# A change to a kernel

A Trainium2 kernel in raw Bass. Each change is traced through the code before it is run; then its result is given, and at the end why.

## The inputs

From the reference program:

~~~python
D_MODEL = 1024
BATCH = 1
SEQ = 256
DEPTH = 2
MLA_HEADS = 6
MLA_NOPE = 64
MLA_ROPE = 32
MLA_V = 64
MLA_Q_RANK = 256
MLA_KV_RANK = 128
ATTN_Q_BLOCK = 128
RET_HEADS = 5
RET_DK = 64
RET_DV = 64
RET_CHUNK = 128
MOBA_HEADS = 5
MOBA_DH = 64
MOBA_BLOCK = 256
MOBA_TOPK = 3
MOBA_Q_CHUNK = 64
ROPE_THETA = 10000.0
LN_EPS = 1e-5
RMS_EPS = 1e-6
D_FF = 2816
N_EXPERTS = 8
TOP_K = 2
D_FF_EXPERT = 3584
DN_ALPHA = (2 * DEPTH) ** 0.25
DN_BETA = (8 * DEPTH) ** -0.25
W_MLA_OUT = MLA_HEADS * MLA_V
W_RET_OUT = RET_HEADS * RET_DV
W_MOBA_OUT = MOBA_HEADS * MOBA_DH
MIX_WIDTH = W_MLA_OUT + W_RET_OUT + W_MOBA_OUT
IN_SIZES = (MLA_Q_RANK, MLA_KV_RANK, MLA_ROPE,
            RET_HEADS * RET_DK, RET_HEADS * RET_DK, RET_HEADS * RET_DV, RET_HEADS * RET_DV,
            MOBA_HEADS * MOBA_DH, MOBA_HEADS * MOBA_DH, MOBA_HEADS * MOBA_DH)
D_IN = sum(IN_SIZES)
N_DENSE = (DEPTH + 1) // 2
N_MOE = DEPTH // 2
DEPTH_2 = 1
N_MEM = 256
D_MIX = D_MODEL
D_SGU = D_MIX // 2
def setup_inputs(seed=0):
    out = dict(first_inputs(seed))
    for name, value in second_inputs(seed + 1).items():
        if name != "x":
            out[name + "_2"] = value
    return out
def setup_inputs(seed=0):
    import zlib
    import numpy as np
    out = dict(_drawn_inputs(seed))
    spreads = {}
    factors = {'q_norm_g': 8.0,
     'kv_norm_g': 4.52,
     'beta_mla': 5.297,
     'beta_moba': 7.538,
     'ffn1_norm_2': 6.266,
     'mix_norm_2': 3.067,
     'sgu_ln_g_2': 8.0,
     'sgu_ln_b_2': 8.0,
     'out_norm_a_2': 5.529,
     'out_norm_b_2': 5.196,
     'cross_norm_2': 8.0,
     'mem_norm_2': 8.0,
     'ffn2_norm_2': 8.0,
     'final_norm_2': 2.755}
    for name, (base, spread) in spreads.items():
        noise = np.random.default_rng([zlib.crc32(name.encode()), seed]).standard_normal(out[name].shape)
        drawn = base * np.exp(spread * noise) if base else spread * noise
        out[name] = __import__('jax').numpy.asarray(drawn.astype(out[name].dtype))
    for name, factor in factors.items():
        out[name] = (out[name] * factor).astype(out[name].dtype)
    return out
~~~

## The kernel

This version passes the check below. Parts that the changes do not touch are left out, as marked.

~~~python
from contextlib import ExitStack
from math import lcm
import numpy as np
import concourse.bass as bass
from concourse import mybir
ALU = mybir.AluOpType
ACT = mybir.ActivationFunctionType
F32 = mybir.dt.float32
F32R = mybir.dt.float32r
I32 = mybir.dt.int32
AX = mybir.AxisListType.X
P = 128
T = 2
S = T * P
D = 1024
KD = D // P
CW = 2048
RAW = 6
SPLIT = 3
LEAD = SPLIT - 1
FU = 256
UNROLL = lcm(RAW, SPLIT, 3) // 3
LB = 3 * UNROLL
# ... lines 24 to 29 left out
RET_H = MOBA_H = 5
# ... lines 31 to 35 left out
C_ROPE, C_PAIR, W_PAIR, C_RG = 384, 416, 384, 2336
O_RET, O_MOBA = 384, 704
D_FF, D_FFE, NE = 2816, 3584, 8
ROUTER = 2 * KD * NE
# ... lines 40 to 52 stand in the diff
PAIR_OF = {head: (p, s) for p, pair in enumerate(PAIRS) for s, head in enumerate(pair)}
# ... lines 54 to 119 left out
NCHUNK = len(WIDTH)
# ... lines 121 to 165 left out
class Chunk:
    def __init__(self, base, it=0):
        self.raw = base % RAW
        self.split = base % SPLIT
        self.width = WIDTH[base]
        self.base = base
        self.n = base + LB * it
        self.landed = 16 * (base // RAW + 1) + (16 * (LB // RAW)) * it
# ... lines 174 to 180 left out
def program(nc, stream, x_in, mem_in, pos_in, consts, route_in, cols_in, rows_in, ws_in, blank_in, out):
    with ExitStack() as ctx:
# ... lines 183 to 185 left out
        def sem(name):
            if name not in sems:
                sems[name] = ctx.enter_context(nc.semaphore(name))
            return sems[name]
# ... lines 190 to 210 left out
        xth = sb("xth", [P, KD, S], F32R)
        xtl = sb("xtl", [P, KD, S], F32R)
        with nc.sbuf_tensor("mem_t", [P, 2, KD, S], F32R) as mem_t:
# ... lines 214 to 220 left out
        qkt = sb("qkt", [P, 2, 512])
# ... lines 222 to 244 left out
        lg = sb("lg", [P, 8, T, NE])
# ... lines 246 to 248 left out
        order = sb("order", [P, NE], I32)
# ... lines 250 to 256 left out
        ps = [ctx.enter_context(nc.psum_tensor(f"ps{b}", [P, 512], F32)) for b in range(8)]
# ... lines 258 to 263 left out
        sg = prob[:, :, 0:FU]
        hs = probt[:, :, 0:FU]
# ... lines 266 to 273 left out
        onehot = hflat[:, a + 4 * P:a + 6 * P].rearrange("p (t s) -> p t s", t=T)
# ... lines 275 to 281 stand in the diff
        kt = cst[:, 0:2 * D].rearrange("p (k s) -> p k s", k=KD)
        mem_rows = [tile[:, :, :, :].rearrange("p t h d -> p (t h d)")[:, 0:D] for tile in (kc, qc)]
        mem_hi, mem_lo = mem_t[:, 0], mem_t[:, 1]
# ... lines 285 to 294 left out
        def pair_columns(p, part, slot=0, heads=2):
            a = C_PAIR + W_PAIR * p + 2 * HD * part + HD * slot
            return slice(a, a + HD * heads)
        landed = [sem(f"landed{n}") for n in range(RAW)]
# ... lines 299 to 304 stand in the diff
        block = ctx.enter_context(nc.Block())
        @block.sync
        def _(sp):
            def load(c, row=None):
                if not (isinstance(c.n, int) and c.n < RAW):
                    sp.wait_ge(lo_done, c.n - RAW + 1)
                src = stream[c.n if row is None else row, :, 0:c.width]
# ... lines 312 to 334 stand in the diff
            sp.dma_start(ident, consts[:, CONST_AT["ident"][0]:CONST_AT["ident"][1]]).then_inc(sem("ident_in"), 16)
            sp.dma_start(bc[:, 1, :], rows_in[1, :].partition_broadcast(P)).then_inc(sem("rows1"), 16)
# ... lines 337 to 351 left out
                sp.wait_ge(sem("final"), t + 1)
# ... lines 353 to 355 left out
        def _(pool):
# ... lines 357 to 403 left out
                    pool.wait_ge(sem("mem_lo"), 4)
# ... lines 405 to 408 left out
            def exchange_rows():
                def offset(n, t, c):
                    return bass.IndirectOffsetOnAxis(ap=rowi[:, n, t, c:c + 1], axis=0)
                def load(e):
                    if e > 1:
                        pool.wait_ge(sem("e_ga"), 2 * e)
                    pool.dma_start(xs, slot_rows[e * P:(e + 1) * P, :]).then_inc(sem("xs_in"), 16)
                def store(e):
                    pool.wait_ge(sem("e_oa"), e + 2)
                    pool.wait_ge(sem("e_od"), e + 2)
                    pool.dma_start(sum_rows[e * P:(e + 1) * P, :], r[:, e % 2, :]).then_inc(sem("y_out"), 16)
                    pool.wait_ge(sem("y_out"), 16 * (e + 1))
                    pool.sem_inc(sem("y_kept"), 1)
# ... lines 422 to 424 left out
                for t in range(T):
# ... lines 426 to 436 stand in the diff
                        pool.indirect_dma_start(yrow[:, t, c, :], None, sum_rows, offset(1, t, c)).then_inc(
# ... lines 438 to 474 left out
        def _(pe):
            def mm3(o, ah, al, bh, bl, start, stop):
                pe.matmul(o, ah, bh, start=start, stop=False, skip_group_check=True)
                pe.matmul(o, ah, bl, start=False, stop=False, skip_group_check=True)
                return pe.matmul(o, al, bh, start=False, stop=stop, skip_group_check=True)
# ... lines 480 to 596 left out
            def ffn(name, units, ready=None, after=None):
# ... lines 598 to 647 left out
                                m.then_inc(sem(f"{('first', 'last')[t]}_half_{name}"), 1)
# ... lines 649 to 652 left out
                def turn(u):
                    pe.wait_ge(*at(name, "hu", 2 * u + 2))
                    for t in range(T):
                        for k in range(2):
                            m = pe.transpose(ps[2][:, k * S + t * P:k * S + (t + 1) * P], hs[:, t, k * P:(k + 1) * P], ident)
                    m.then_inc(unit_sem(name, "ut"), 1)
                def unit(u, base, it, first):
                    gate_up(Chunk(base, it), Chunk(base + 1, it))
                    down(Chunk(base + 2, it), u - 1, first, False)
                    turn(u)
# ... lines 663 to 692 left out
                straight = 4 if after else 0
# ... lines 694 to 704 left out
            def experts():
                first_chunk = AT["f1"]
                def gather_first(g):
# ... lines 708 to 711 left out
                    m.then_inc(sem("e_ga"), 1)
# ... lines 713 to 722 stand in the diff
                            pe.wait_ge(sem("e_gx"), j + 1)
                        wh = whi[:, c.split, :].rearrange("p (k n) -> p k n", k=4)
# ... lines 725 to 731 stand in the diff
# ... lines 732 to 743 left out
                def down(c, u, q, first, last, final=False, halves=range(2)):
# ... lines 745 to 758 left out
                def turn(u):
                    pe.wait_ge(sem("e_h"), u + 1)
                    for k in range(2):
                        m = pe.transpose(ps[1][:, k * P:(k + 1) * P], hs[:, 0, k * P:(k + 1) * P], ident)
                    m.then_inc(sem("e_ut"), 1)
                def turn_gates():
                    pe.wait_ge(sem("rt_gated"), 1)
                    pe.wait_ge(sem("e_gx"), 3)
# ... lines 767 to 769 left out
                def scatter_last(t):
                    for n in range(2):
                        if t == 0:
# ... lines 773 to 834 stand in the diff
# ... lines 835 to 881 left out
                def outputs(n):
                    pt = probt[:, n % 2, :]
                    pe.wait_ge(*at("dil", "pt", n + 1))
                    if n >= 2:
                        pe.wait_ge(*at("dil", "o", n - 1))
                    col = C_PAIR2 + W_PAIR2 * (n // 2) + 2 * P + HD * (n % 2)
                    v = [h[:, t, col:col + HD] for t in range(T)]
                    o = ps[B_O + n % 2]
                    pe.matmul(o[:, 0:HD], pt[:, 0:P], v[0], start=True, stop=True)
                    pe.matmul(o[:, HD:2 * HD], pt[:, P:2 * P], v[0], start=True, stop=False)
                    pe.matmul(o[:, HD:2 * HD], pt[:, 2 * P:3 * P], v[1], start=False, stop=True).then_inc(sem("od"), 1)
# ... lines 893 to 904 left out
                    pe.wait_ge(sem("mem_lo"), b)
# ... lines 906 to 1218 left out
                    pe.sem_inc(sem("e_ga"), 2 * NE)
# ... lines 1220 to 1316 left out
        def _(act):
# ... lines 1318 to 1323 left out
            def hi(c):
                act.wait_ge(landed[c.raw], c.landed)
                if not (isinstance(c.n, int) and c.n < SPLIT):
                    act.wait_ge(used, c.n - SPLIT + 1)
                act.activation(whi[:, c.split, 0:c.width], raw[:, c.raw, 0:c.width], ACT.Copy).then_inc(hi_done, 1)
            def hi_half(c, n):
                if n == 0:
                    act.wait_ge(landed[c.raw], c.landed)
                    act.wait_ge(used, c.n - SPLIT + 1)
                cut = slice(CW // 2 * n, CW // 2 * (n + 1))
                m = act.activation(whi[:, c.split, cut], raw[:, c.raw, cut], ACT.Copy)
                if n == 1:
                    m.then_inc(hi_done, 1)
# ... lines 1337 to 1349 left out
                                       scale=cols[:, gain + k:gain + k + 1]).then_inc(sem("xh"), 1)
# ... lines 1351 to 1356 left out
                                       ACT.Copy).then_inc(sem("xh"), 1)
# ... lines 1358 to 1360 left out
                                       scale=cols[:, gain + k:gain + k + 1]).then_inc(sem("xh"), 1)
# ... lines 1362 to 1373 left out
                                   ps[X_TURNS[t][b]][:, :].rearrange("p (k s) -> p k s", k=4), ACT.Copy).then_inc(sem("xh"), 1)
# ... lines 1375 to 1414 left out
            def ffn(name, units, scaled=None, aside=None, after=None):
# ... lines 1416 to 1424 left out
                                       scale=rstd[:, t:t + 1] if scaled else 1.0).then_inc(unit_sem(name, "sg"), 1)
# ... lines 1426 to 1443 left out
                straight = 4 if after else 0
# ... lines 1445 to 1451 left out
                for u in range(2 + straight + loops * UNROLL, units):
                    unit(u, first_chunk + 3 * u - 1, 0, 3, last=u == units - 1)
# ... lines 1454 to 1462 stand in the diff
                    act.wait_ge(*done)
                    if e in FEW:
                        act.activation(r[0:SLOTS_FEW, q, 0:512], ps[2 + 4 * q][SLOTS_FEW:P, :], ACT.Copy).then_inc(sem("e_fold"), 1)
# ... lines 1466 to 1531 stand in the diff
                for n, done in ((0, (sem("e_first_half"), 1)), (1, (used, first_chunk + 3 * U_MOE))):
                    act.wait_ge(*done)
                    act.activation(r[:, 1, n * 512:(n + 1) * 512], ps[6 + n][:, :], ACT.Copy).then_inc(sem("e_oa"), 1)
# ... lines 1535 to 1584 left out
                                       scale=cols[:, COLS[f"mix{l}"] + k:COLS[f"mix{l}"] + k + 1]).then_inc(sem("xh"), 1)
# ... lines 1586 to 1654 left out
                m.then_inc(sem("mem_hi"), 1)
# ... lines 1656 to 1685 left out
                        act.sem_inc(sem("e_oa"), NE + 1)
# ... lines 1687 to 1770 left out
        def _(dve):
# ... lines 1772 to 1787 left out
            def lo_half(c, n):
                if n == 0:
                    dve.wait_ge(hi_done, c.n + 1)
                cut = slice(CW // 2 * n, CW // 2 * (n + 1))
                m = dve.tensor_tensor(wlo[:, c.split, cut], raw[:, c.raw, cut], f32(whi[:, c.split, cut]), ALU.subtract)
                if n == 1:
                    m.then_inc(lo_done, 1)
# ... lines 1795 to 1908 left out
            def evac(stage, g, t, dst, width, bank, scale=None):
# ... lines 1910 to 1914 left out
# ... lines 1915 to 1921 stand in the diff
                            lo(Chunk(n + j, it))
# ... lines 1923 to 1929 stand in the diff
                                                         in1=ps[banks[t]][:, FU:2 * FU], op0=ALU.mult, op1=ALU.mult)
# ... lines 1931 to 1935 left out
                    if last:
                        for t in range(T):
                            dve.wait_ge(*at(name, "hh", u + 1 + t))
                            dve.tensor_tensor(htl[:, 0:2, t * P:(t + 1) * P], ps[2 + t][:, 0:S].rearrange("p (k s) -> p k s", k=2),
                                              f32(hth[:, 0:2, t * P:(t + 1) * P]), ALU.subtract).then_inc(unit_sem(name, "ht"), 1)
                        return
                    dve.wait_ge(*at(name, "hh", u + 1))
                    dve.tensor_tensor(htl[:, 0:2, :], ps[2][:, :].rearrange("p (k s) -> p k s", k=2),
                                      f32(hth[:, 0:2, :]), ALU.subtract).then_inc(unit_sem(name, "ht"), 1)
# ... lines 1945 to 1965 stand in the diff
                link(dve.scalar_tensor_tensor(out=r[:, t, :], in0=r[:, t, :], scalar=mv[:, t, 0:1], in1=bc[:, 0, :],
                                              op0=ALU.subtract, op1=ALU.mult))
# ... lines 1968 to 1992 left out
            def split_last(t):
                for k in range(KD):
# ... lines 1995 to 1997 left out
                    dve.scalar_tensor_tensor(out=xtl[:, k, cut], in0=ps[TURN_BANKS[k % 4]][:, (k // 4) * S + t * P:(k // 4) * S + (t + 1) * P],
                                             scalar=cols[:, gain:gain + 1], in1=f32(xth[:, k, cut]), op0=ALU.mult,
# ... lines 2000 to 2010 stand in the diff
                    if e in FEW:
                        dve.wait_ge(sem("e_fold"), FEW.index(e) + 1)
                        dve.tensor_tensor(r[0:SLOTS_FEW, q, 0:512], ps[2 + 4 * q][0:SLOTS_FEW, :], r[0:SLOTS_FEW, q, 0:512], ALU.add)
                        dve.wait_ge(sem("e_oa"), e + 2)
                        dve.tensor_tensor(r[0:SLOTS_FEW, q, 512:D], ps[3 + 4 * q][0:SLOTS_FEW, :], r[0:SLOTS_FEW, q, 512:D],
                                          ALU.add).then_inc(sem("e_od"), 1)
                        return
                    dve.tensor_copy(r[:, q, 512:D], ps[3 + 4 * q][:, :]).then_inc(sem("e_od"), 1)
# ... lines 2019 to 2023 left out
                def add_first(t, n):
                    dve.wait_ge(sem("yg_in"), 16 * 2 * T)
                    dve.wait_ge(sem("x_scaled"), t + 1)
                    cut = slice(512 * n, 512 * n + 512)
                    dve.scalar_tensor_tensor(out=yrow[:, t, 0, cut], in0=yrow[:, t, 0, cut], scalar=share[:, t, 0:1],
                                             in1=x[:, t, cut], op0=ALU.mult, op1=ALU.add).then_inc(sem("y_mixed"), 1)
                def add_second(t, n):
                    dve.wait_ge(sem("y_mixed"), 2 * t + n + 1)
# ... lines 2032 to 2062 stand in the diff
                    if few:
                        dve.tensor_tensor(hth[:, 0:2, SLOTS_FEW:P], turned[:, :, 0:SLOTS_FEW],
                                          f32(hth[:, 0:2, 0:SLOTS_FEW]), ALU.subtract).then_inc(sem("e_ht"), 1)
                    else:
# ... lines 2067 to 2104 stand in the diff
                m.then_inc(sem("rt_one"), 1)
                dve.sem_inc(sem("e_od"), 1)
                advance(first_chunk)
                order_of_experts()
# ... lines 2109 to 2121 stand in the diff
                first_of_last_norm(scattered)
# ... lines 2123 to 2127 left out
            def order_of_experts():
# ... lines 2129 to 2131 left out
                mine = counts[:, 0].unsqueeze(2).to_broadcast([P, NE, NE])
# ... lines 2133 to 2171 left out
            def share_of_choice(c):
                ends = ends_of_choices()
                link(dve.tensor_tensor(lg[:, 7], lg[:, 2], ends[:, :, c].unsqueeze(2).to_broadcast([P, T, NE]), ALU.is_equal))
                link(dve.tensor_tensor(lg[:, 7], lg[:, 7], lg[:, 5], ALU.mult))
                link(dve.tensor_tensor(lg[:, 7], lg[:, 7], stays.unsqueeze(1).to_broadcast([P, T, NE]), ALU.mult))
                link(dve.tensor_reduce(share[:, :, c], lg[:, 7], AX, ALU.add))
# ... lines 2178 to 2383 left out
                dve.wait_ge(sem("mem_hi"), b + 1)
# ... lines 2385 to 2388 left out
                m.then_inc(sem("mem_lo"), 1)
# ... lines 2390 to 2397 left out
            for l in range(DEPTH):
# ... lines 2399 to 2408 left out
                if l == 1:
# ... lines 2410 to 2428 left out
                    with dve.Else():
                        dve.sem_inc(sem("e_od"), NE + 1)
# ... lines 2431 to 2436 left out
                        for c in range(2):
# ... lines 2438 to 2445 stand in the diff
                        advance(AT["f2"] + LEAD - 1)
                        dve.wait_ge(used, AT["f1"] + 3 * U_MOE)
# ... lines 2448 to 2587 left out
                                         op0=ALU.mult, op1=ALU.mult).then_inc(sem("final"), 1)
# ... lines 2589 to 2626 left out
def lay_out_stream(a):
    big = np.zeros((NCHUNK, P, CW), np.float32)
# ... lines 2629 to 2642 left out
        units = gate.shape[0] * gate.shape[2] // FU
        per = units // gate.shape[0]
        first_chunk = AT[name]
# ... lines 2646 to 2654 left out
    first = np.cumsum([0, 256, 128, 32] + [320] * 7)
# ... lines 2656 to 2658 left out
    order = [np.arange(C_PAIR)]
    for pair in PAIRS:
        order += [head_columns(f"{kind} {part}", n) for part in "qkv" for kind, n in pair]
    order = np.concatenate(order + [head_columns("gate", n) for n in range(RET_H)])
# ... lines 2663 to 2680 left out
    for n, at_column, cut in ((AT["o1"] + 4, KEYS_AT, slice(0, 256)), (AT["router"], ROUTER, slice(256, 512))):
# ... lines 2682 to 2687 left out
    for e in range(NE):
        n = AT["f1"] + 3 * U_E * e
        for u in range(U_E):
            cut = slice(u * FU, (u + 1) * FU)
            gu = np.concatenate([a[f"exp_w_{part}"][0, e, :, cut].reshape(KD, P, FU) for part in ("gate", "up")], axis=2)
# ... lines 2693 to 2699 stand in the diff
# ... lines 2700 to 2747 left out
~~~

## The check

Each version is built for the chip and then run in the instruction-level simulator with its race detector on. The run must end, and the outputs must be finite and agree with the reference within bounds. A version can fail by a data race, a semaphore race, a deadlock, NaN or inf, wrong values, a read of memory that it has not written, or a refusal by the build. The simulator fills memory that was never written with NaN and refuses most reads of bytes that still belong to an earlier tile.

## Change 1, to the kernel above

~~~diff
--- before.py
+++ after.py
@@ -40,13 +40,25 @@
 U_FF = D_FF // FU
 U_E = D_FFE // FU
 U_MOE = NE * U_E
-ROUNDS_E = 3 * U_E // RAW
-GATHER_AT = (6, 9)
 FEW = (2, 4, 6)
 SLOTS_FEW = P // 2
 RANK_AT = (0, 1, 5, 2, 6, 3, 7, 4)
 MIXED_AT = 8
-GATED_AT, GATES_TURN_AT, X_SCALED_AT = 6, 8, 7
+def slot_of(e, j):
+    if e == 0 or e == NE - 1:
+        return U_E * e + j
+    return U_E * (2 * ((e - 1) // 2) + 1) + 2 * j + (e - 1) % 2
+SLOT = sorted(((e, j) for e in range(NE) for j in range(U_E)), key=lambda u: slot_of(*u))
+GATED_AT, GATES_TURN_AT, X_SCALED_AT = slot_of(0, 6), slot_of(0, 8), slot_of(1, 7)
+SHARES_AT, ROWS_BACK_AT = (slot_of(1, 6), slot_of(1, 8)), slot_of(1, 9)
+GATHERS = {slot_of(0, 6): (1, 0), slot_of(0, 9): (1, 1), slot_of(0, 11): (2, 0), slot_of(0, 13): (2, 1)}
+for _e in range(3, NE):
+    _beside, _j = (_e - 1) // 2 * 2 - 1, 5 if _e % 2 else 9
+    for _g in range(2):
+        GATHERS[slot_of(_beside, _j + _g)] = (_e, _g)
+LOOPED = {slot_of(0, 2): 2, slot_of(NE - 1, 2): 2}
+for _e in range(1, NE - 1, 2):
+    LOOPED.update({slot_of(_e, 2): 3, slot_of(_e, 11): 3})
 NEG = -1e30
 PAIRS = ((("ret", 0), ("ret", 1)), (("ret", 2), ("ret", 3)), (("ret", 4), ("moba", 0)),
          (("moba", 1), ("moba", 2)), (("moba", 3), ("moba", 4)))
@@ -275,7 +287,7 @@
         gated = hflat[:, a + 6 * P:a + 8 * P].rearrange("p (t s) -> p t s", t=T)
         spread = qc[:, :, :, :].rearrange("p t h d -> p (t h d)")[:, 0:S]
         xs = kc[:, :, :, :].rearrange("p t h d -> p (t h d)")[:, 0:D]
-        gexp = qkt[:, 0, 0:U_MOE].rearrange("p (n t) -> p n t", t=T)
+        gexp = qkt[:, 0, 0:T * U_MOE].rearrange("p (n t) -> p n t", t=T)
         lg3 = qkt[:, 1, 0:4 * NE * NE].rearrange("p (a t e f) -> p a t e f", a=2, t=T, e=NE)
         moved = lg3[:, 0]
         place = qkt[:, 0, 256:256 + NE * NE].rearrange("p (q e) -> p q e", q=NE)
@@ -299,6 +311,10 @@
         hi_done = sem("hi_done")
         lo_done = sem("lo_done")
         used = sem("used")
+        def lane(e):
+            hi, lo = (mem_hi, mem_lo) if e in FEW else (xth, xtl)
+            q = (e // 2 - 1) % 2 if e in FEW else (e + 1) // 2 % 2
+            return hi, lo, slice(q * P, (q + 1) * P)
         def f32(ap):
             return ap.bitcast(F32)
         lone_keys = [tile[:, :, 3 * P:4 * P] for tile in (prob, probt)]
@@ -312,23 +328,39 @@
                 sp.dma_start(raw[:, c.raw, 0:c.width], src).then_inc(landed[c.raw], 16)
             def load_experts():
                 first = AT["f1"]
-                for n, row in enumerate((0, 1, 3, 4, 5)):
-                    load(Chunk(first + n), first + row)
-                with sp.Fori(0, ROUNDS_E - 1) as it:
-                    for j in range(LB):
-                        load(Chunk(first + LB - 1 + j, it), it * LB + first + LB + j)
+                last_down = 3 * U_E - 1
+                def base_of(e):
+                    return sp.value_load(order[0:1, e:e + 1], min_val=first, max_val=first + 3 * U_E * (NE - 1))
+                def load_slot(s, gate_up, down, it=0):
+                    base = first - 1 + 3 * s
+                    load(Chunk(base, it), gate_up)
+                    load(Chunk(base + 1, it), gate_up + 1)
+                    load(Chunk(base + 2, it), down)
+                load(Chunk(first), first)
+                load(Chunk(first + 1), first + 1)
+                load_slot(1, first + 3, first + 2)
+                with sp.Fori(0, U_E // 2 - 1) as it:
+                    for j in (2, 3):
+                        load_slot(j, it * LB + first + 3 * j, it * LB + first + 3 * j - 1, it)
                 sp.wait_ge(sem("rt_order"), 1)
                 last = first
-                for e in range(1, NE):
-                    mine = sp.value_load(order[0:1, e:e + 1], min_val=first, max_val=first + 3 * U_E * (NE - 1))
-                    base = first - 1 + 3 * U_E * e
-                    for j in range(LB):
-                        load(Chunk(base + j), last + 2 if j == 2 else mine + j)
-                    with sp.Fori(0, ROUNDS_E - 1) as it:
-                        for j in range(LB):
-                            load(Chunk(base + LB + j, it), mine + it * LB + LB + j)
-                    last = mine
-                load(Chunk(first + 3 * U_MOE - 1), last + 2)
+                for e in range(1, NE - 1, 2):
+                    s = slot_of(e, 0)
+                    a, b = base_of(e), base_of(e + 1)
+                    load_slot(s, a, last + last_down)
+                    load_slot(s + 1, b, a + 2)
+                    with sp.Fori(0, U_E - 1) as it:
+                        load_slot(s + 2, a + it * 3 + 3, b + it * 3 + 2, it)
+                        load_slot(s + 3, b + it * 3 + 3, a + it * 3 + 5, it)
+                    last = b
+                s = slot_of(NE - 1, 0)
+                a = base_of(NE - 1)
+                load_slot(s, a, last + last_down)
+                load_slot(s + 1, a + 3, a + 2)
+                with sp.Fori(0, U_E // 2 - 1) as it:
+                    for j in (2, 3):
+                        load_slot(s + j, a + it * LB + 3 * j, a + it * LB + 3 * j - 1, it)
+                load(Chunk(first + 3 * U_MOE - 1), a + last_down)
             for t in range(T):
                 sp.dma_start(r[:, t, :], x_in[t * P:(t + 1) * P, :]).then_inc(sem(f"x_in{t}"), 16)
             sp.dma_start(bc[:, 0, :], rows_in[0, :].partition_broadcast(P)).then_inc(sem("rows0"), 16)
@@ -426,11 +458,17 @@
                     for c in range(2):
                         pool.indirect_dma_start(slot_rows, offset(0, t, c), x[:, t, :], None).then_inc(sem("xg_in"), 16)
                 pool.wait_ge(sem("xg_in"), 16 * 2 * T)
-                load(1)
-                for e in range(NE - 2):
-                    load(e + 2)
-                    store(e)
-                store(NE - 2)
+                for e in range(1, 4):
+                    load(e)
+                store(0)
+                for e in range(4, NE, 2):
+                    load(e)
+                    if e + 1 < NE:
+                        load(e + 1)
+                    for done in (e - 3, e - 2):
+                        store(done)
+                for done in (NE - 3, NE - 2):
+                    store(done)
                 pool.wait_ge(sem("rt_back"), 1)
                 for t in range(T):
                     for c in range(2):
@@ -713,10 +751,12 @@
                 def turn_rows(e, g):
                     if g == 0:
                         pe.wait_ge(sem("xs_in"), 16 * e)
+                    pe.wait_ge(sem("e_gx"), 2 * e - 1 + g)
                     for k in range(4):
                         m = pe.transpose(ps[4 + g][:, k * P:(k + 1) * P], xs[:, (4 * g + k) * P:(4 * g + k + 1) * P], ident)
                     m.then_inc(sem("e_ga"), 1)
-                def gate_up(q, a, b, first=False):
+                def gate_up(e, a, b, first=False):
+                    xh, xl, mine = lane(e)
                     for j, c in enumerate((a, b)):
                         chunk(c)
                         if first:
@@ -725,7 +765,7 @@
                         wl = wlo[:, c.split, :].rearrange("p (k n) -> p k n", k=4)
                         for k in range(4):
                             kk = 4 * j + k
-                            m = mm3(ps[0][:, :], xth[:, kk, q * P:(q + 1) * P], xtl[:, kk, q * P:(q + 1) * P],
+                            m = mm3(ps[0][:, :], xh[:, kk, mine], xl[:, kk, mine],
                                     wh[:, k, :], wl[:, k, :], start=(kk == 0), stop=(kk == 7))
                         m.then_inc(used, 1)
                 def down_few(c, u, q, first, last):
@@ -773,62 +813,50 @@
                             pe.wait_ge(sem("e_oa"), NE + 1 + n)
                         pe.matmul(ps[4 + 2 * t + n][:, :], spread[:, t * P:(t + 1) * P], r[:, 1, n * 512:(n + 1) * 512],
                                   start=True, stop=True).then_inc(sem("e_sc"), 1)
-                def unit(e, q, j, base, rounds, u, few_now=False, few_before=False):
-                    if j == 0 and not (isinstance(u, int) and u == 0):
+                def slot(s, it=0):
+                    e, j = SLOT[s]
+                    u, base = s + 2 * it, first_chunk - 1 + 3 * s
+                    if s == 0:
+                        gate_up(e, Chunk(first_chunk), Chunk(first_chunk + 1), first=True)
+                        turn(0)
+                        return
+                    if j == 0:
                         pe.wait_ge(sem("e_gx"), 2 * (e + 1))
-                    if j == GATES_TURN_AT and isinstance(e, int) and e == 0:
+                    if s == GATES_TURN_AT:
                         turn_gates()
-                    gate_up(q, Chunk(base, rounds), Chunk(base + 1, rounds))
-                    if j in GATHER_AT and e is not None:
-                        if j == GATHER_AT[0] and isinstance(e, int) and e == 1:
+                    gate_up(e, Chunk(base, it), Chunk(base + 1, it))
+                    if s in GATHERS:
+                        if GATHERS[s] == (2, 0):
                             pe.wait_ge(sem("rt_spread"), 1)
-                        turn_rows(e + 1, GATHER_AT.index(j))
-                    if j == 1 and not (isinstance(u, int) and u == 1):
-                        pe.wait_ge(sem("e_oa"), e)
-                        pe.wait_ge(sem("e_od"), e)
-                    if isinstance(u, int) and u == 1:
+                        turn_rows(*GATHERS[s])
+                    done, n = SLOT[s - 1]
+                    if n == 0 and done > 0:
+                        pe.wait_ge(sem("e_oa"), done)
+                        pe.wait_ge(sem("e_od"), done)
+                    if s == 1:
                         pe.wait_ge(*at("wk", "ev", 4))
-                    if not (isinstance(u, int) and u == 0):
-                        (down_few if (few_now if j != 0 else few_before) else down)(
-                            Chunk(base + 2, rounds), u - 1, 1 - q if j == 0 else q, j == 1, j == 0)
+                    if s == U_MOE - 1:
+                        down(Chunk(base + 2), u - 1, done % 2, False, False, halves=(0,))
+                        turn(u)
+                        down(Chunk(base + 2), u - 1, done % 2, False, False, halves=(1,))
+                        return
+                    (down_few if done in FEW else down)(Chunk(base + 2, it), u - 1, done % 2, n == 0, n == U_E - 1)
                     turn(u)
-                def final_unit(q, base, rounds, u):
-                    gate_up(q, Chunk(base, rounds), Chunk(base + 1, rounds))
-                    down(Chunk(base + 2, rounds), u - 1, q, False, False, halves=(0,))
-                    turn(u)
-                    down(Chunk(base + 2, rounds), u - 1, q, False, False, halves=(1,))
-                def expert(e, q, rounds, last=False):
-                    base = first_chunk - 1
-                    ahead = None if last else e
-                    few = e in FEW
-                    if isinstance(e, int) and e == 0:
-                        gate_up(q, Chunk(first_chunk), Chunk(first_chunk + 1), first=True)
-                        turn(0)
-                    else:
-                        unit(e, q, 0, base, rounds, U_E * e, few, e - 1 in FEW)
-                    unit(e, q, 1, base + 3, rounds, U_E * e + 1, few)
-                    for lo_u, hi_u in ((2, 6), (6, 10), (10, U_E)):
-                        if lo_u == 6:
-                            for j in range(lo_u, hi_u):
-                                unit(ahead, q, j, base + 3 * j, rounds, U_E * e + j, few)
-                            continue
-                        if last and hi_u == U_E:
-                            for j in range(lo_u, U_E - 1):
-                                unit(None, q, j, base + 3 * j, rounds, U_E * e + j)
-                            final_unit(q, base + 3 * (U_E - 1), rounds, U_E * e + U_E - 1)
-                            continue
-                        with pe.Fori(0, (hi_u - lo_u) // 2) as it:
-                            for j in range(lo_u, lo_u + 2):
-                                unit(None, q, j if j > 2 else -1, base + 3 * j, rounds + it, U_E * e + j + it * 2, few)
                 pe.wait_ge(sem("rt_one"), 1)
                 pe.wait_ge(*at("wk", "ev", 2))
                 for g in range(2):
                     gather_first(g)
                 keys(FILL["gather"])
-                expert(0, 0, 0)
-                for e in range(1, NE - 1):
-                    expert(e, e % 2, e * ROUNDS_E)
-                expert(NE - 1, 1, (NE - 1) * ROUNDS_E, last=True)
+                s = 0
+                while s < U_MOE:
+                    if s in LOOPED:
+                        with pe.Fori(0, LOOPED[s]) as it:
+                            slot(s, it)
+                            slot(s + 1, it)
+                        s += 2 * LOOPED[s]
+                    else:
+                        slot(s)
+                        s += 1
                 down(Chunk(first_chunk + 3 * U_MOE - 1), U_MOE - 1, 1, False, True, final=True)
                 for t in range(T):
                     scatter_last(t)
@@ -1454,9 +1482,10 @@
                 cursor[0] = first_chunk + 3 * units - 1 + LEAD
             def experts():
                 first_chunk = AT["f1"]
-                def gathered(q, g, n):
-                    act.wait_ge(sem("e_ga"), n)
-                    act.activation(xth[:, 4 * g:4 * g + 4, q * P:(q + 1) * P], ps[4 + g][:, :].rearrange("p (k s) -> p k s", k=4),
+                def gathered(e, g):
+                    act.wait_ge(sem("e_ga"), 2 * e + g + 1)
+                    xh, _, mine = lane(e)
+                    act.activation(xh[:, 4 * g:4 * g + 4, mine], ps[4 + g][:, :].rearrange("p (k s) -> p k s", k=4),
                                    ACT.Copy).then_inc(sem("e_gh"), 1)
                 def outputs(e, q, done):
                     act.wait_ge(sem("y_kept"), e + 1)
@@ -1466,66 +1495,54 @@
                         act.activation(r[0:SLOTS_FEW, q, 512:D], ps[3 + 4 * q][SLOTS_FEW:P, :], ACT.Copy).then_inc(sem("e_oa"), 1)
                         return
                     act.activation(r[:, q, 0:512], ps[2 + 4 * q][:, :], ACT.Copy).then_inc(sem("e_oa"), 1)
-                def unit(e, q, j, base, rounds, u, chunks=3, final=False, few=False):
+                def slot(s, it=0):
+                    e, j = SLOT[s]
+                    few, final, chunks = e in FEW, s == U_MOE - 1, 2 if s == 0 else 3
+                    u, base = s + 2 * it, first_chunk + 3 * s - (1 if s else 0)
                     n = base + LEAD
                     for i in range(chunks - 1):
-                        hi(Chunk(n + i, rounds))
-                    act.wait_ge(used, base + LB * rounds + 2)
+                        hi(Chunk(n + i, it))
+                    act.wait_ge(used, base + LB * it + 2)
                     act.activation(sg[:, 0, :], ps[0][:, 0:FU], ACT.Silu).then_inc(sem("e_sg"), 1)
-                    if j == X_SCALED_AT and isinstance(e, int) and e == 1:
+                    if s == X_SCALED_AT:
                         act.wait_ge(sem("xg_in"), 16 * 2 * T)
                         for t in range(T):
                             act.activation(x[:, t, :], x[:, t, :], ACT.Copy, scale=float(ALPHA)).then_inc(sem("x_scaled"), 1)
-                    if j == GATES_TURN_AT and isinstance(e, int) and e == 0:
+                    if s == GATES_TURN_AT:
                         act.wait_ge(sem("rt_turned"), 1)
                         act.activation(spread, ps[4][:, 0:S], ACT.Copy).then_inc(sem("rt_spread"), 1)
-                    if j in GATHER_AT and e is not None:
-                        g = GATHER_AT.index(j)
-                        gathered(1 - q, g, 2 * (e + 1) + g + 1)
+                    if s in GATHERS:
+                        gathered(*GATHERS[s])
                     if final:
-                        hi_half(Chunk(n + chunks - 1, rounds), 0)
+                        hi_half(Chunk(n + chunks - 1), 0)
                     else:
-                        hi(Chunk(n + chunks - 1, rounds))
+                        hi(Chunk(n + chunks - 1, it))
                     act.wait_ge(sem("e_ut"), u + 1)
                     cut = slice(P, 2 * P) if final else slice(0, SLOTS_FEW) if few else slice(0, P)
                     turned = ps[1][:, 0:2 * P].rearrange("p (k s) -> p k s", k=2)
                     act.activation(hth[:, 0:2, cut], turned[:, :, 0:SLOTS_FEW] if few else turned, ACT.Copy).then_inc(
                         sem("e_hh"), 1)
                     if final:
-                        hi_half(Chunk(n + chunks - 1, rounds), 1)
-                    if j == 0 and chunks == 3:
-                        outputs(e - 1, 1 - q, (used, base + LB * rounds + 3))
-                def expert(e, q, rounds, last=False):
-                    base = first_chunk - 1
-                    ahead = None if last else e
-                    few = e in FEW
-                    if isinstance(e, int) and e == 0:
-                        unit(e, q, 0, first_chunk, 0, 0, chunks=2)
-                    else:
-                        unit(e, q, 0, base, rounds, U_E * e, few=few)
-                    unit(e, q, 1, base + 3, rounds, U_E * e + 1, few=few)
-                    for lo_u, hi_u in ((2, 6), (6, 10), (10, U_E)):
-                        if lo_u == 6:
-                            for j in range(lo_u, hi_u):
-                                unit(ahead, q, j, base + 3 * j, rounds, U_E * e + j, few=few)
-                            continue
-                        if last and hi_u == U_E:
-                            for j in range(lo_u, hi_u):
-                                unit(None, q, -1, base + 3 * j, rounds, U_E * e + j, final=j == U_E - 1)
-                            continue
-                        with act.Fori(0, (hi_u - lo_u) // 2) as it:
-                            for j in range(lo_u, lo_u + 2):
-                                unit(None, q, -1, base + 3 * j, rounds + it, U_E * e + j + it * 2, few=few)
+                        hi_half(Chunk(n + chunks - 1), 1)
+                    if s > 0 and SLOT[s - 1][1] == U_E - 1:
+                        done = SLOT[s - 1][0]
+                        outputs(done, done % 2, (used, base + 3))
                 act.sem_inc(sem("e_oa"), 1)
                 for g in range(2):
-                    gathered(0, g, g + 1)
+                    gathered(0, g)
                 advance(first_chunk + LEAD - 1)
                 for b in range(2, 4):
                     evac_turned("wk", kt, b, WK_BANKS)
-                expert(0, 0, 0)
-                for e in range(1, NE - 1):
-                    expert(e, e % 2, e * ROUNDS_E)
-                expert(NE - 1, 1, (NE - 1) * ROUNDS_E, last=True)
+                s = 0
+                while s < U_MOE:
+                    if s in LOOPED:
+                        with act.Fori(0, LOOPED[s]) as it:
+                            slot(s, it)
+                            slot(s + 1, it)
+                        s += 2 * LOOPED[s]
+                    else:
+                        slot(s)
+                        s += 1
                 cursor[0] = first_chunk + 3 * U_MOE - 1 + LEAD
                 advance(AT["f2"] + LEAD - 1)
                 act.wait_ge(sem("y_kept"), NE)
@@ -1915,7 +1932,7 @@
                 m.then_inc(sem("ev1"), 1)
             def ffn(name, units, gated=False, scaled=None, aside=None, after=None):
                 first_chunk = AT[name]
-                def unit(u, base, it, chunks, pair, banks=(0, 1), last=False, split=0):
+                def unit(u, base, it, chunks, banks=(0, 1), last=False, split=0):
                     n = base + LEAD
                     for j in range(split, chunks - 1):
                         if n + j < NCHUNK:
@@ -1923,7 +1940,7 @@
                     for t in range(T):
                         dve.wait_ge(*at(name, "sg", 2 * u + t + 1))
                         if gated:
-                            m = dve.scalar_tensor_tensor(out=hs[:, t, :], in0=sg[:, t, :], scalar=gexp[:, pair, t:t + 1],
+                            m = dve.scalar_tensor_tensor(out=hs[:, t, :], in0=sg[:, t, :], scalar=gexp[:, u, t:t + 1],
                                                          in1=ps[banks[t]][:, FU:2 * FU], op0=ALU.mult, op1=ALU.mult)
                         elif scaled:
                             m = dve.scalar_tensor_tensor(out=hs[:, t, :], in0=sg[:, t, :], scalar=rstd[:, t:t + 1],
@@ -1945,21 +1962,20 @@
                 advance(first_chunk + LEAD - 1)
                 if scaled:
                     dve.wait_ge(*at(scaled, "rs", 1))
-                unit(0, first_chunk, 0, 2, 0, split=cursor[0] - first_chunk - LEAD)
-                unit(1, first_chunk + 2, 0, 3, 0, banks=(3, 1))
+                unit(0, first_chunk, 0, 2, split=cursor[0] - first_chunk - LEAD)
+                unit(1, first_chunk + 2, 0, 3, banks=(3, 1))
                 if aside:
                     aside()
                 straight = 4 if after else 0
                 for n in range(straight):
-                    unit(2 + n, first_chunk + 5 + 3 * n, 0, 3, 0)
+                    unit(2 + n, first_chunk + 5 + 3 * n, 0, 3)
                     after(n)
                 loops = (units - 3 - straight) // UNROLL
                 with dve.Fori(0, loops) as it:
                     for j in range(UNROLL):
-                        unit(it * UNROLL + 2 + straight + j, first_chunk + 5 + 3 * (straight + j), it, 3,
-                             it * (UNROLL // 2) + 1 + j // 2)
+                        unit(it * UNROLL + 2 + straight + j, first_chunk + 5 + 3 * (straight + j), it, 3)
                 for u in range(2 + straight + loops * UNROLL, units):
-                    unit(u, first_chunk + 3 * u - 1, 0, 3, u // 2, last=u == units - 1)
+                    unit(u, first_chunk + 3 * u - 1, 0, 3, last=u == units - 1)
                 cursor[0] = first_chunk + 3 * units - 1 + LEAD
             def normalize(t):
                 dve.wait_ge(*at("ln2_1", "mv", t + 1))
@@ -2000,11 +2016,11 @@
                                              op1=ALU.subtract).then_inc(sem("xt"), 1)
             def experts():
                 first_chunk = AT["f1"]
-                def gathered(q, g, n):
-                    dve.wait_ge(sem("e_gh"), n)
-                    cut = slice(q * P, (q + 1) * P)
-                    dve.tensor_tensor(xtl[:, 4 * g:4 * g + 4, cut], ps[4 + g][:, :].rearrange("p (k s) -> p k s", k=4),
-                                      f32(xth[:, 4 * g:4 * g + 4, cut]), ALU.subtract).then_inc(sem("e_gx"), 1)
+                def gathered(e, g):
+                    dve.wait_ge(sem("e_gh"), 2 * e + g + 1)
+                    xh, xl, mine = lane(e)
+                    dve.tensor_tensor(xl[:, 4 * g:4 * g + 4, mine], ps[4 + g][:, :].rearrange("p (k s) -> p k s", k=4),
+                                      f32(xh[:, 4 * g:4 * g + 4, mine]), ALU.subtract).then_inc(sem("e_gx"), 1)
                 def outputs(e, q, done):
                     dve.wait_ge(sem("y_kept"), e + 1)
                     dve.wait_ge(*done)
@@ -2032,31 +2048,33 @@
                     cut = slice(512 * n, 512 * n + 512)
                     dve.scalar_tensor_tensor(out=yrow[:, t, 0, cut], in0=yrow[:, t, 1, cut], scalar=share[:, t, 1:2],
                                              in1=yrow[:, t, 0, cut], op0=ALU.mult, op1=ALU.add).then_inc(sem("y_sum"), 1)
-                def unit(e, q, j, base, rounds, u, chunks=3, final=False, few=False):
+                def slot(s, it=0):
+                    e, j = SLOT[s]
+                    few, final, chunks = e in FEW, s == U_MOE - 1, 2 if s == 0 else 3
+                    u, base = s + 2 * it, first_chunk + 3 * s - (1 if s else 0)
                     n = base + LEAD
                     ahead = chunks - 2 if final else chunks - 1
                     for i in range(ahead):
-                        lo(Chunk(n + i, rounds))
+                        lo(Chunk(n + i, it))
                     if final:
-                        lo_half(Chunk(n + ahead, rounds), 0)
+                        lo_half(Chunk(n + ahead), 0)
                     dve.wait_ge(sem("e_sg"), u + 1)
                     dve.tensor_tensor(hs[:, 0, :], sg[:, 0, :], ps[0][:, FU:2 * FU], ALU.mult).then_inc(sem("e_h"), 1)
-                    if j in GATHER_AT and e is not None:
-                        g = GATHER_AT.index(j)
-                        gathered(1 - q, g, 2 * (e + 1) + g + 1)
-                    if isinstance(e, int) and e == 0 and j == GATED_AT:
+                    if s in GATHERS:
+                        gathered(*GATHERS[s])
+                    if s == GATED_AT:
                         for t in range(T):
                             m = dve.tensor_scalar(gated[:, t], slots, lg[:, 6, t, NE - 1:NE], lg[:, 5, t, NE - 1:NE],
                                                   ALU.is_equal, ALU.mult)
                         m.then_inc(sem("rt_gated"), 1)
-                    if isinstance(e, int) and e == 1 and j in (6, 8):
-                        share_of_choice(j // 2 - 3)
-                    if isinstance(e, int) and e == 1 and j == 9:
+                    if s in SHARES_AT:
+                        share_of_choice(SHARES_AT.index(s))
+                    if s == ROWS_BACK_AT:
                         rows_back()
                     if final:
-                        lo_half(Chunk(n + ahead, rounds), 1)
+                        lo_half(Chunk(n + ahead), 1)
                     else:
-                        lo(Chunk(n + chunks - 1, rounds))
+                        lo(Chunk(n + chunks - 1, it))
                     dve.wait_ge(sem("e_hh"), u + 1)
                     cut = slice(P, 2 * P) if final else slice(0, P)
                     turned = ps[1][:, 0:2 * P].rearrange("p (k s) -> p k s", k=2)
@@ -2067,38 +2085,19 @@
                         dve.tensor_tensor(htl[:, 0:2, cut], turned, f32(hth[:, 0:2, cut]), ALU.subtract).then_inc(
                             sem("e_ht"), 1)
                     if final:
-                        lo(Chunk(n + chunks - 1, rounds))
-                    if j == 0 and chunks == 3:
-                        outputs(e - 1, 1 - q, (used, base + LB * rounds + 3))
-                def expert(e, q, rounds, last=False):
-                    base = first_chunk - 1
-                    ahead = None if last else e
-                    few = e in FEW
-                    if isinstance(e, int) and e == 0:
-                        unit(e, q, 0, first_chunk, 0, 0, chunks=2)
-                    else:
-                        unit(e, q, 0, base, rounds, U_E * e, few=few)
-                    unit(e, q, 1, base + 3, rounds, U_E * e + 1, few=few)
-                    for lo_u, hi_u in ((2, 6), (6, 10), (10, U_E)):
-                        if lo_u == 6:
-                            for j in range(lo_u, hi_u):
-                                unit(ahead, q, j, base + 3 * j, rounds, U_E * e + j, few=few)
-                                if last and j >= MIXED_AT:
-                                    add_first((j - MIXED_AT) // 2, (j - MIXED_AT) % 2)
-                            continue
-                        if last and hi_u == U_E:
-                            for j in range(lo_u, hi_u):
-                                unit(None, q, -1, base + 3 * j, rounds, U_E * e + j, final=j == U_E - 1)
-                                if j < MIXED_AT + 2 * T:
-                                    add_first((j - MIXED_AT) // 2, (j - MIXED_AT) % 2)
-                                    add_second((j - MIXED_AT) // 2 - 1, (j - MIXED_AT) % 2)
-                                elif j < U_E - 1:
-                                    for n in range(2):
-                                        add_second(1, n)
-                            continue
-                        with dve.Fori(0, (hi_u - lo_u) // 2) as it:
-                            for j in range(lo_u, lo_u + 2):
-                                unit(None, q, -1, base + 3 * j, rounds + it, U_E * e + j + it * 2, few=few)
+                        lo(Chunk(n + chunks - 1))
+                    if s > 0 and SLOT[s - 1][1] == U_E - 1:
+                        done = SLOT[s - 1][0]
+                        outputs(done, done % 2, (used, base + 3))
+                    if e == NE - 1 and j >= MIXED_AT:
+                        n = j - MIXED_AT
+                        if n < 2 * T:
+                            add_first(n // 2, n % 2)
+                        if T <= n < 2 * T:
+                            add_second(0, n % 2)
+                        if n == 2 * T:
+                            for a in range(2):
+                                add_second(1, a)
                 places_of_choices()
                 for t in range(T):
                     m = dve.tensor_scalar(onehot[:, t], slots, lg[:, 6, t, 0:1], None, ALU.is_equal)
@@ -2109,13 +2108,19 @@
                 places_in_order()
                 rows_of_choices()
                 gates_of_choices()
-                gathered(0, 0, 1)
-                gathered(0, 1, 2)
+                gathered(0, 0)
+                gathered(0, 1)
                 advance(first_chunk + LEAD - 1)
-                expert(0, 0, 0)
-                for e in range(1, NE - 1):
-                    expert(e, e % 2, e * ROUNDS_E)
-                expert(NE - 1, 1, (NE - 1) * ROUNDS_E, last=True)
+                s = 0
+                while s < U_MOE:
+                    if s in LOOPED:
+                        with dve.Fori(0, LOOPED[s]) as it:
+                            slot(s, it)
+                            slot(s + 1, it)
+                        s += 2 * LOOPED[s]
+                    else:
+                        slot(s)
+                        s += 1
                 cursor[0] = first_chunk + 3 * U_MOE - 1 + LEAD
                 advance(AT["f2"] + LEAD - 1)
                 dve.wait_ge(sem("y_sum"), 2 * T)
@@ -2438,8 +2443,14 @@
                             share_of_choice(c)
                         rows_back()
                         for t in range(T):
-                            m = dve.tensor_copy(gexp[:, :, t].rearrange("p (e n) -> p e n", e=NE),
-                                                lg[:, 5, t].unsqueeze(2).to_broadcast([P, NE, U_MOE // 2 // NE]))
+                            for e in (0, NE - 1):
+                                a = slot_of(e, 0)
+                                dve.tensor_copy(gexp[:, a:a + U_E, t], lg[:, 5, t, e:e + 1].to_broadcast([P, U_E]))
+                            a, b = slot_of(1, 0), slot_of(NE - 1, 0)
+                            m = dve.tensor_copy(
+                                gexp[:, a:b, t].rearrange("p (q j c) -> p q j c", j=U_E, c=2),
+                                lg[:, 5, t, 1:NE - 1].rearrange("p (q c) -> p q c", c=2).unsqueeze(2).to_broadcast(
+                                    [P, NE // 2 - 1, U_E, 2]))
                         m.then_inc(sem("rt_gexp"), 1)
                         dve.wait_ge(sem("rt_gexp"), 1)
                         ffn("f1", U_MOE, gated=True)
@@ -2693,7 +2704,7 @@
             v = gu.transpose(1, 0, 2)
             big[n + 3 * u] = v[:, 0:4].reshape(P, CW)
             big[n + 3 * u + 1] = v[:, 4:8].reshape(P, CW)
-            big[n + 3 * ((u + 1) % U_E) + 2] = a["exp_w_down"][0, e, cut].reshape(2, P, D).transpose(1, 0, 2).reshape(P, CW)
+            big[n + 3 * u + 2] = a["exp_w_down"][0, e, cut].reshape(2, P, D).transpose(1, 0, 2).reshape(P, CW)
     ffn("f2", a["ffn1_w_gate_2"], a["ffn1_w_up_2"], a["ffn1_w_down_2"])
     half_row = 512
     order = [np.arange(2 * half_row)]
~~~

### Trace

1. The hunks in order.
- Constants: ROUNDS_E and GATHER_AT go; slot_of, SLOT, GATHERS and LOOPED come in.
- gexp widens to T*U_MOE columns of qkt.
- lane(e) puts the FEW experts in mem_hi/mem_lo and the others in xth/xtl.
- sync: load_experts follows slot order.
- gpsimd: new order of load and store.
- PE: turn_rows waits on e_gx; gate_up uses lane; slot(s, it) replaces unit/expert; banks ps[0], ps[1], ps[2+4q], ps[3+4q], ps[4+g].
- ACT: gathered, outputs and slot; semaphores e_gh, e_oa, e_fold, e_hh.
- DVE: ffn loses pair; gathered, slot, e_od, e_ht; the dense gexp fill.
- lay_out_stream: each down chunk moves beside its own unit.

2. Constants. U_E = 3584/256 = 14 and U_MOE = 112. UNROLL = lcm(6,3,3)//3 = 2, so LB = 6. Expert 0 has slots 0..13. Experts 1 and 2 interleave over 14..41 (1 on even slots, 2 on odd), 3 and 4 over 42..69, 5 and 6 over 70..97, and expert 7 has 98..111. GATHERS: 6 and 9 for expert 1, 11 and 13 for 2, 24 and 26 for 3, 32 and 34 for 4, 52 and 54 for 5, 60 and 62 for 6, 80 and 82 for 7. LOOPED: 2 (2 trips, 2..5), 18 (3 trips, 18..23), 36 (36..41), 46 (46..51), 64 (64..69), 74 (74..79), 92 (92..97), 100 (100..103). No gather slot lies inside a loop.

3. gexp: T*U_MOE = 224 columns, and place starts at column 256 of the same row. No overlap.

4. sync loads. Does each slot get the down rows of the slot before it? Slot 14 loads `last + last_down`, row 41 of expert 0. Slot 15 loads `a + 2`, unit (1,0). Loop trip 0: slot 16 loads b+2 for (2,0), slot 17 loads a+5 for (1,1). Trip 12: slot 40 loads b+38 for (2,12), slot 41 loads a+41 for (1,13). Slot 42 loads `last + last_down` of expert 2. This agrees with `big[n + 3 * u + 2]`. Chunk numbers step by LB = 6 per two slots, so raw and split phases and landed stay right. Closed.

5. Lanes. xth half: experts 0, 1, 3, 5, 7 give 0, 1, 0, 1, 0. Expert 3 is gathered at slots 24 and 26, after expert 0 ended at slot 13; expert 5 at 52 and 54, after expert 1 ended at 40; expert 7 at 80 and 82, after expert 3 ended at 68. The mem half: 2, 4, 6 give 0, 1, 0, and expert 6 at 60 and 62 follows expert 2's end at 41. A transpose enters PE's queue after those matmuls, and ACT waits on its e_ga. What else shares mem_t's bytes after its `with` closes rests on left out lines; undecided.

6. Gathers. `pe.wait_ge(sem("e_gx"), 2 * e - 1 + g)` for (1,0) asks for 1 and for (2,0) asks for 3, which means the previous gather in ps[4+g] was read. load(2) waits e_ga 4 (slot 9), load(3) waits 6 (slot 13), and store(0) waits for outputs(0) at slot 14. PE's xs_in counts 16*e match the loads' order. No cycle here: load(4) needs e_ga 8 (slot 26), load(5) needs 10 (slot 34), and store(1) comes after them.

7. Outputs. ACT and DVE call outputs under `if s > 0 and SLOT[s - 1][1] == U_E - 1:`. Which slots, by static s? The last units are (0,13) at slot 13, (1,13) at slot 40, (2,13) at slot 41. outputs(0) must run at slot 14, outputs(1) at slot 41, outputs(2) at slot 42. Is slot 41 traced with s = 41? The driver at s = 36 finds LOOPED[36] = 3, traces `slot(s, it)` with s = 36 and `slot(s + 1, it)` with s = 37, then sets s = 42. Slot 41 is therefore s = 37 with it = 2. The Python test is evaluated once: SLOT[36] = (1, 11), and 11 is not 13. outputs(1) is never emitted on either engine. PE's slot 41 likewise takes n = 11, so the closing down of (1,13) goes without its stop flag. The same holds for (3,13) at slot 69 and (5,13) at slot 97. outputs(0), (2), (4), (6) are emitted at 14, 42, 70 and 98, all outside loops.

8. Does anything else make up the count? e_oa starts with `act.sem_inc(sem("e_oa"), 1)`, and outputs(0) makes it 2. outputs(1) should have made it 3. At slot 42 ACT runs outputs(2). It waits for y_kept 3; the starting value of y_kept lies in left out lines. Suppose the wait is met, with store(0) done: ACT increments e_fold and then e_oa, to 3.

9. DVE at slot 42 runs outputs(2). Expert 2 is in FEW, so after e_fold 1 it meets `dve.wait_ge(sem("e_oa"), e + 2)`, which is 4. The value is 3. Who raises it? The next ACT outputs is outputs(4), at slot 70. The other printed e_oa increments are the final copies, after all 112 slots, and `act.sem_inc(sem("e_oa"), NE + 1)`, whose neighbouring lines are left out; experts() adds its own starting 1, so that larger one does not read as part of this path. ACT cannot reach slot 70: within a slot or two it waits for e_ut or used, which come from PE, and PE's turn waits for e_h, which DVE alone raises after the point where it stands.

10. PE also stops on its own: down of (4,0) at slot 44 has `pe.wait_ge(sem("e_oa"), done)` with done = 4. store(1) on gpsimd waits for e_od 3, and e_od is 2 (start 1 plus outputs(0)), since DVE has not reached outputs(2)'s increment. If y_kept were instead short at step 8, ACT would need store(1), which needs that same e_od. Each supposition ends in the same standstill.

11. Could a race show up before slot 42? Expert 1 accumulates in ps[6] and ps[7], expert 2 in ps[2] and ps[3], the gathers in ps[4] and ps[5]: disjoint banks. turn_gates at slot 8 puts its result in ps[4], where ACT reads spread. The next transpose there is (2,0) at slot 11, behind `pe.wait_ge(sem("rt_spread"), 1)`. Slot 43 could open ps[6] again with start, but nothing reads expert 1's sums there, so there is no pair to race. The Trainium skill's PSUM page makes a clash of two engines on a bank an error; no such pair appears in the printed lines.

12. The dense branch: gexp[:, a:b] is filled as (q, j, c), the order of slot_of. Its fill is DVE copies within SBUF, legal operands. Whether this branch runs on the given inputs depends on left out lines.

13. Weighing. The certain fault on the expert path is the missing outputs of experts 1, 3 and 5, because the last trip of the second pair loop hides a slot that needs its own code. The first consequence is DVE waiting for e_oa 4 with the count at 3, at slot 42, before any wrong number can leave the kernel. The mem_t overlay is only possible. The forecast is a hang; the remaining doubt is whether the expert path is the one taken.

Verdict before the run: it deadlocks (chance of passing: 4 in 100).

### Result

The version deadlocked.

~~~text
DeadlockException: Deadlock detected!
simulate(): machine quiescent with 18 timeline(s) still parked — deadlock:
  core 0 I-1141: parked on SemWait { wait: SyncWait { sync_type: semaphore, id: 147, ant_name: Some("e_od"), wait_mode: sem_ge_imm, wait_value: Some(3), wait_reg: None }, receive_overhead_ns: 8 }
  core 0 I-11748: parked on SemWait { wait: SyncWait { sync_type: semaphore, id: 197, ant_name: Some("e_ut"), wait_mode: sem_ge_imm, wait_value: Some(44), wait_reg: None }, receive_overhead_ns: 8 }
  core 0 I-14750: parked on SemWait { wait: SyncWait { sync_type: semaphore, id: 146, ant_name: Some("e_oa"), wait_mode: sem_ge_imm, wait_value: Some(4), wait_reg: None }, receive_overhead_ns: 7 }
[cut]
~~~

## Trying a fix

Steps 7 to 9 found this: `e_oa` parked for 4 is `outputs(2)` waiting at 3, `e_od` for 3 is `store(1)`, and `e_ut` for 44 is ACT's slot 43. Each pair's tail loop must end before its last two slots; two trips leave them straight.

~~~diff
--- before.py
+++ after.py
@@ -59,5 +59,5 @@
 LOOPED = {slot_of(0, 2): 2, slot_of(NE - 1, 2): 2}
 for _e in range(1, NE - 1, 2):
-    LOOPED.update({slot_of(_e, 2): 3, slot_of(_e, 11): 3})
+    LOOPED.update({slot_of(_e, 2): 3, slot_of(_e, 11): 2})
 NEG = -1e30
 PAIRS = ((("ret", 0), ("ret", 1)), (("ret", 2), ("ret", 3)), (("ret", 4), ("moba", 0)),
~~~

Slots 40 and 41, 68 and 69, 96 and 97 are now traced with their own numbers, so PE closes units (1,13), (3,13) and (5,13) and both engines emit their outputs. The counts then reach `e_oa` 8 before the final copies, as `NE + 1` expects. Chunk numbers stay the same. Stores between adjacent outputs can still be met in order. Later slots have not run yet, and overlays in left-out lines remain the main risk. Chance of passing: 80 in 100.

The patched version passed the check.

The patch cures the fault: the increments of experts 1, 3 and 5 are back in the program. It gives up one rolled trip per pair; the patched version was not run on a chip. "`e_od` for 3 is `store(1)`" is likely, not proven: PE's down at slot 43 waits for the same count. "Must end before its last two slots" is too strong: only the last slot needs its own code, and the two-slot body brings the other.

## Why change 1 failed

The rule comes from the code: a Python test on `s` is decided once per traced body, so every trip of a `Fori` takes the branches of the traced slot, whatever its real slot. Before the change, outputs(e - 1) hung on j == 0, a unit that `expert` called outside its loops, and the last unit of an expert needed no code of its own, except the last expert's, whose closing units `expert` traced outside its loops. A chip would hang too, the increments being absent from the program.

The trace in hindsight. The forecast was right, and by the real cause. Steps 7 to 9 decided it.

Step 10 is false in "PE also stops on its own: down of (4,0) at slot 44": PE stops a slot earlier, in the down of (3,0) at slot 43, where `e_oa` 3 is met but `e_od` 3 is not. Step 11's "Slot 43 could open ps[6] again with start" is false for the same reason: that wait for `e_od` stands before the down, so `ps[6]` is not opened again.

The result settles step 8's doubt: ACT got past its `y_kept` wait of 3, since it parked on `e_ut` 44. It also settles that the expert path ran. Step 5's overlay of `mem_t` rested on left-out lines; the patched version keeps it, and the check passed it. The run of the expert path leaves step 12's dense branch untested.

To carry over. When units move into a runtime loop whose body is chosen by Python tests on a static slot number, map every trip back to its real slot and check that no trip needs code, such as a closing copy or stop flag, that the traced slot's test leaves out, and that none gets code meant for the traced slot alone.
